# A change to a kernel

A Trainium2 kernel in raw Bass. Each change is traced through the code before it is run; then its result is given, and at the end why.

## The inputs

From the reference program:

~~~python
D_MODEL = 1024
BATCH = 1
SEQ = 128
DEPTH = 1
DEC_BATCH = 1
DEC_SEQ = 512
PAST_LEN = 128
GRID_W = 64
RMS_EPS = 1e-6
DN_HEADS = 8
DN_DK = 128
DN_DV = 128
DN_WK = DN_HEADS * DN_DK
DN_WV = DN_HEADS * DN_DV
DN_CONV = 3
DN_CHUNK = 64
NA_HEADS = 8
NA_HD = 64
NA_W = NA_HEADS * NA_HD
NA_KR = 8
NA_KC = 16
NA_QCB = 16
NA_SLAB = 32
NA_NCB = GRID_W // NA_QCB
FFN_HIDDEN = -(-8 * D_MODEL // (3 * 256)) * 256
OFF_Z = 2 * DN_WK + DN_WV
OFF_BETA = OFF_Z + DN_WV
OFF_A = OFF_BETA + 2 * DN_HEADS
OFF_NA = OFF_A + 2 * DN_HEADS
OFF_GATE = OFF_NA + 3 * NA_W
N_IN = OFF_GATE + 2 * D_MODEL
kernel_name = 'hybrid_deltanet_natten_dit_step'
_drawn_inputs = setup_inputs
def setup_inputs(seed: int = 0) -> dict:
    key = jax.random.key(seed)
    ks = jax.random.split(key, 26)
    f32 = jnp.float32
    D = D_MODEL
    def nrm(k, shape, s):
        return jax.random.normal(k, shape, f32) * s
    dt = jnp.exp(jax.random.uniform(ks[13], (DEPTH, 2, DN_HEADS), f32, math.log(1e-3), math.log(1e-1)))
    return {
        'x_prompt': nrm(ks[0], (BATCH, SEQ, D), 1.0),
        'x_sample': nrm(ks[1], (DEC_BATCH, DEC_SEQ, D), 1.0),
        'c': nrm(ks[2], (DEC_BATCH, D), 1.0),
        'cache_na_k': nrm(ks[3], (DEC_BATCH, DEPTH, PAST_LEN, NA_HEADS, NA_HD), 1.0),
        'cache_na_v': nrm(ks[4], (DEC_BATCH, DEPTH, PAST_LEN, NA_HEADS, NA_HD), 1.0),
        'state_dn': nrm(ks[5], (DEC_BATCH, DEPTH, 2, DN_HEADS, DN_DK, DN_DV), DN_DK ** -0.5),
        'c_ctx': nrm(ks[6], (D,), 1.0),
        'w_ada': nrm(ks[7], (DEPTH, D, 6 * D), 0.5 * D ** -0.5),
        'b_ada': nrm(ks[8], (DEPTH, 6 * D), 0.02),
        'norm1_g': 1.0 + nrm(ks[9], (DEPTH, D), 0.02),
        'w_in': nrm(ks[10], (DEPTH, D, N_IN), D ** -0.5),
        'dn_conv': nrm(ks[11], (DEPTH, DN_CONV, 2 * DN_WK + DN_WV), DN_CONV ** -0.5),
        'dn_a_log': jnp.log(jax.random.uniform(ks[12], (DEPTH, 2, DN_HEADS), f32, 1.0, 16.0)),
        'dn_dt_bias': dt + jnp.log(-jnp.expm1(-dt)),
        'dn_norm_g': 1.0 + nrm(ks[14], (DEPTH, DN_DV), 0.02),
        'w_pa': nrm(ks[15], (DEPTH, DN_WV, D), DN_WV ** -0.5),
        'na_qnorm_g': 1.0 + nrm(ks[16], (DEPTH, NA_HD), 0.02),
        'na_knorm_g': 1.0 + nrm(ks[17], (DEPTH, NA_HD), 0.02),
        'na_rpb': nrm(ks[18], (DEPTH, NA_HEADS, 2 * NA_KR - 1, 2 * NA_KC - 1), 0.1),
        'w_pb': nrm(ks[19], (DEPTH, NA_W, D), NA_W ** -0.5),
        'w_out': nrm(ks[20], (DEPTH, D, D), D ** -0.5),
        'norm2_g': 1.0 + nrm(ks[21], (DEPTH, D), 0.02),
        'ffn_w1': nrm(ks[22], (DEPTH, D, FFN_HIDDEN), D ** -0.5),
        'ffn_w3': nrm(ks[23], (DEPTH, D, FFN_HIDDEN), D ** -0.5),
        'ffn_w2': nrm(ks[24], (DEPTH, FFN_HIDDEN, D), FFN_HIDDEN ** -0.5),
    }
def setup_inputs(seed=0):
    import zlib
    import numpy as np
    out = dict(_drawn_inputs(seed))
    spreads = {}
    factors = {'cache_na_k': 5.32,
     'cache_na_v': 3.913,
     'state_dn': 6.653,
     'dn_norm_g': 26.873,
     'na_qnorm_g': 8.0,
     'na_knorm_g': 8.21,
     'na_rpb': 64.0,
     'norm2_g': 8.0}
    for name, (base, spread) in spreads.items():
        noise = np.random.default_rng([zlib.crc32(name.encode()), seed]).standard_normal(out[name].shape)
        drawn = base * np.exp(spread * noise) if base else spread * noise
        out[name] = jnp.asarray(drawn.astype(out[name].dtype))
    for name, factor in factors.items():
        out[name] = (out[name] * factor).astype(out[name].dtype)
    return out
~~~

## The kernel

This version passes the check below. Parts that the changes do not touch are left out, as marked.

~~~python
from contextlib import ExitStack
import numpy as np
import concourse.bass as bass
from concourse import mybir
F32 = mybir.dt.float32
F32R = mybir.dt.float32r
ACT = mybir.ActivationFunctionType
ALU = mybir.AluOpType
AX = mybir.AxisListType
ds = bass.ds
P = 128
D = 1024
KD = D // P
CTX, LAT = 128, 512
TOK = LAT + CTX
NT = TOK // P
CT = LAT // P
EPS = 1e-6
H, DK = 8, 128
U = 2 * NT
# ... lines 21 to 23 left out
NA_H, NA_D = 8, 64
NA_W = NA_H * NA_D
# ... lines 26 to 30 left out
KP = NA_W // P
GRID_W, ROWS = 64, 8
KR, KC = 8, 16
# ... lines 34 to 38 left out
LE, GE, GT, LT, ID, ONE = range(6)
# ... lines 40 to 58 left out
class Steps:
    def __init__(self, sem, names):
        self.sem, self.names, self.at = sem, names, {n: i + 1 for i, n in enumerate(names)}
# ... lines 62 to 67 left out
    def value(self, turn, name):
        return (turn + 1) * self.n + self.at[name]
def wait_apart(e, passed, *waits):
    values = [value if isinstance(value, int) else e.to_reg(value) for _, value in waits]
    e.wait_ge(passed, 1)
    for (sem, _), value in zip(waits, values):
# ... lines 74 to 85 left out
def act_steps():
    names = ["decay", "silu q", "silu k", "silu v", "square", "norm", "kq", "k rows", "L diag", "L pairs", "P5", "Y5", "P6", "Y6"]
    for s in range(NT):
        if s:
            names += [f"qs {s} {d}" for d in "fb"]
# ... lines 91 to 98 stand in the diff
    for n in (1, 2, 3, 4):
        names += [f"P{n}", f"X{n}", f"XT{n}"]
    names += ["X64", "XT diag", "Y5", "XT64", "P6", "Y6"]
# ... lines 102 to 131 left out
def build(nc, A):
    top = ExitStack()
    with top:
        def sb(name, shape, stack=top, dtype=F32):
            return stack.enter_context(nc.sbuf_tensor(name, shape, dtype))
        def sem(name):
            return top.enter_context(nc.semaphore(name))
        sq_c = sb("sq_c", [P, 6, P])
# ... lines 140 to 147 left out
        oT = sb("oT", [P, H, TOK])
        naT = sb("naT", [P, KP, TOK])
        W = sb("W", [P, 4, KD, P])
        ps = top.enter_context(nc.psum_tensor("ps", [P, 8, 512], F32))
# ... lines 152 to 158 stand in the diff
        w_in = A["w_in"][0].rearrange("(k p) n -> p k n", p=P)
        w_ada = A["w_ada"][0].rearrange("(k p) n -> p k n", p=P)
# ... lines 161 to 171 left out
        rms_done = sem("rms_done")
        rstd_done = sem("rstd_done")
        xn_done = sem("xn_done")
        h_done = sem("h_done")
        ada_mm = sem("ada_mm")
        ada_row = sem("ada_row")
        ada_out = sem("ada_out")
# ... lines 179 to 184 stand in the diff
        prm_done = sem("prm_done")
        zero_done = sem("zero_done")
        ld_w = {k: sem(f"ld_w_{k}") for k in "qkvz"}
        strip = {k: sem(f"strip_{k}") for k in "qkvz"}
        raw = {k: sem(f"raw_{k}") for k in "qkv"}
        conv_part = sem("conv_part")
        bk_part = sem("bk_part")
# ... lines 192 to 199 stand in the diff
        pe_dn = Steps(sem("pe_dn"), pe_steps())
        act_dn = Steps(sem("act_dn"), act_steps())
        dve_dn = Steps(sem("dve_dn"), dve_steps())
        pool_dn = Steps(sem("pool_dn"), POOL_STEPS)
        ld_fq = [sem(f"ld_fq{j}") for j in range(3)]
# ... lines 205 to 256 left out
        WA = sb("WA", [P, 4, KD, P], work)
        start = work.enter_context(ExitStack())
        xin = sb("xin", [P, NT, D], start)
        rows = sb("rows", [P, 2, P], start)
        sqx = sb("sqx", [P, 2, TOK], start)
        rstd = sb("rstd", [P, TOK], start)
        rms = sb("rms", [P, TOK], start)
        wba = sb("wba", [P, KD, 4 * H], start)
        ba = sb("ba", [P, NT, 4 * H], start)
# ... lines 266 to 294 stand in the diff
        Pc = sb("Pc", [P, U, 32], dn)
        Yc = sb("Yc", [P, U, 32], dn)
        XTd = sb("XTd", [P, U, P], dn)
        X64 = sb("X64", [P, U, 64], dn)
# ... lines 299 to 309 stand in the diff
        orm = sb("orm", [P, NT], dn)
        orn = sb("orn", [P, NT], dn)
        dn.close()
        na = work.enter_context(ExitStack())
        fq = WA[:, :, :, :].rearrange("p s k c -> p (s k c)")[:, 0:KP * TOK].rearrange("p (s c) -> p s c", s=KP)
        fk = W[:, :, :, :].rearrange("p s k c -> p (s k c)")[:, 0:KP * TOK].rearrange("p (s c) -> p s c", s=KP)
        fv = sb("fv", [P, KP, TOK], na)
        qkv = sb("qkv", [P, 3, NT, NA_W], na)
# ... lines 318 to 366 left out
        SEG = ((0, LAT), (LAT, CTX))
# ... lines 368 to 377 left out
        def _(e):
            e.dma_start(sq_c[:, :, :], A["squares"].rearrange("p (a b) -> p a b", a=6)).then_inc(ld_const, 16)
            e.dma_start(lv_c[:, :, :], A["levels"].rearrange("p (a b) -> p a b", b=32)).then_inc(ld_const, 16)
            e.dma_start(rows[0:48, 0, :], A["b_ada"][0].rearrange("(r c) -> r c", c=P)).then_inc(ld_vec, 16)
            e.dma_start(rows[48:56, 0, :], A["norm1_g"][0].rearrange("(r c) -> r c", c=P)).then_inc(ld_vec, 16)
            e.dma_start(rows[56:64, 0, :], A["norm2_g"][0].rearrange("(r c) -> r c", c=P)).then_inc(ld_vec, 16)
            e.dma_start(rows[64:65, 0, :], A["dn_norm_g"]).then_inc(ld_vec, 16)
            e.dma_start(rows[65:73, 0, :], A["c"][0].rearrange("(r c) -> r c", c=P)).then_inc(ld_vec, 16)
            e.dma_start(rows[73:81, 0, :], A["c_ctx"].rearrange("(r c) -> r c", c=P)).then_inc(ld_vec, 16)
            e.dma_start(rows[0:72, 1, :], A["dn_conv"][0].rearrange("t (r c) -> (t r) c", c=P)).then_inc(ld_vec, 16)
# ... lines 388 to 390 left out
            e.dma_start(alog[:, :], A["dn_a_log"].rearrange("o d h -> o (d h)").partition_broadcast(P)).then_inc(ld_ba, 16)
            e.dma_start(dtb[:, :], A["dn_dt_bias"].rearrange("o d h -> o (d h)").partition_broadcast(P)).then_inc(ld_ba, 16)
            e.dma_start(wba[:, :, :], w_in[:, :, OFF_BETA:OFF_BETA + 4 * H]).then_inc(ld_ba, 16)
            for s in range(4):
                e.dma_start(WA[:, s, :, :], w_ada[:, :, s * P:(s + 1) * P]).then_inc(ld_wa[s], 16)
            with e.Fori(1, 4) as i:
                for s in range(4):
                    if s % 2 == 0:
                        e.wait_ge(ada_mm, i * 2 + (s // 2 - 1))
                    e.dma_start(WA[:, s, :, :], w_ada[:, :, ds((i * 4 + s) * P, P)]).then_inc(ld_wa[s], 16)
# ... lines 401 to 403 left out
            def head(h, more):
                for d in range(2):
                    e.wait_ge(pe_dn.sem, pe_dn.value(h - 1, f"ks {NT - 1} b"))
                    e.wait_ge(dve_dn.sem, dve_dn.value(h - 1, f"S {NT - 2} b"))
                    e.dma_start(S[:, d, :], A["state_dn"][0, 0, d, ds(h, 1), :, :].rearrange("o k v -> k (o v)")).then_inc(ld_S, 16)
                e.wait_ge(strip["z"], h + 1)
                e.dma_start(W[:, slot["z"], :, :], w_in[:, :, ds(OFF_Z + h * P, P)]).then_inc(ld_w["z"], 16)
                if more:
                    for kind in "qkv":
                        off = "qkv".index(kind) * D
                        e.wait_ge(strip[kind], h + 1)
                        e.dma_start(W[:, slot[kind], :, :], w_in[:, :, ds(off + (h + 1) * P, P)]).then_inc(ld_w[kind], 16)
                for s in range(4):
                    e.wait_ge(pe_dn.sem, pe_dn.value(h - 1, "ada rows"))
                    e.dma_start(WA[:, s, :, :], w_ada[:, :, ds((16 + h * 4 + s) * P, P)]).then_inc(ld_wa[s], 16)
                def extra_in(j):
                    e.wait_ge(strip_e, h * NE + (j + 1))
# ... lines 421 to 446 stand in the diff
            e.dma_start(rpb_dram[0:1, 32 + NA_H * RPB:], zrow[:, :]).then_inc(rpb_pad, 16)
            e.dma_start(rpb_dram[0:1, 32:32 + NA_H * RPB], A["na_rpb"][0].rearrange("h a b -> (h a b)").unsqueeze(0)).then_inc(rpb_pad, 16)
# ... lines 449 to 451 left out
            e.dma_start(rpb_rows_dram[:, :].rearrange("c (r x) -> r c x", x=3 * KC), shifted).then_inc(rpb_rows, 16)
            e.wait_ge(dve_dn.sem, dve_dn.value(H - 1, "o out"))
            e.wait_ge(act_dn.sem, act_dn.value(H - 1, "ada"))
            e.wait_ge(pe_dn.sem, pe_dn.value(H - 1, "turn o"))
            e.wait_ge(pool_dn.sem, pool_dn.value(H - 1, "A"))
            e.dma_start(fv[:, :, :], ext_dram[2 * KP:3 * KP, :, :].rearrange("s p c -> p s c")).then_inc(ld_fq[2], 16)
# ... lines 458 to 463 left out
            def bias_in(p, hh):
                for r in range(ROWS):
                    src = rpb_rows_dram[:, ds(((2 * p + hh) * (2 * KR - 1) + KR - 1 - r) * 3 * KC, ROWS * 3 * KC)]
                    e.dma_start(bias[r * KC:(r + 1) * KC, hh, :, :], src.rearrange("c (r x) -> c r x", r=ROWS)).then_inc(ld_bias[hh], 16)
# ... lines 468 to 470 left out
            e.dma_start(A["new_v"][0, 0].rearrange("t h d -> t (h d)"), qkv[:, 2, CT, :]).then_inc(st_v, 16)
# ... lines 472 to 474 left out
            def merge_in(f, i):
                w, k = merge_w[i]
                e.dma_start(W[:, i, 0:k, :], w[:, :, ds((2 * f + i // 2) * P, P)]).then_inc(ld_m[i], 16)
# ... lines 478 to 480 left out
            def pair(p, more):
                following = e.snap(p + 1) if more else None
                e.wait_ge(dve_na.sem, dve_na.value(p, "k rows"))
                e.dma_start(A["new_k"][0, 0].rearrange("t h d -> t (h d)")[:, ds(p * P, P)], krow_n[:, CT, :]).then_inc(st_k, 16)
# ... lines 485 to 491 left out
            e.wait_ge(st_k, 16 * KP + 16)
# ... lines 493 to 553 left out
        def _(e):
# ... lines 555 to 557 left out
            e.transpose(ps[:, 0, 128:200], rows[0:72, 1, :], sq_c[0:72, ID, 0:72]).then_inc(vec_turned, 1)
# ... lines 559 to 584 left out
            e.wait_ge(ada_row, 10)
# ... lines 586 to 602 stand in the diff
                for b, (a, n) in enumerate(SEG):
                    m = e.matmul(ps[:, b, 0:n], W[:, slot[kind], k, :], hT[:, k, a:a + n], start=k == 0, stop=k == KD - 1, skip_group_check=True)
# ... lines 605 to 638 stand in the diff
                    for b, (a, n) in enumerate(SEG):
# ... lines 640 to 645 stand in the diff
                for d in range(2):
# ... lines 647 to 657 stand in the diff
                        m = e.matmul(ps[:, 7, 256 + w * NT + t:257 + w * NT + t], sqkq[:, t, w, :], sq_c[:, ONE, 0:1], start=True, stop=True, skip_group_check=True)
                pe_dn.done(m, "norm")
                for t in range(NT):
                    m = e.matmul(ps[:, 5 + t // 2, (t % 2) * 256:(t % 2) * 256 + 256], kq[:, t, 0, :], kq[:, t, :, :], start=True, stop=True, skip_group_check=True)
                pe_dn.done(m, "kq")
                wait(act_dn, "decay")
                wait(act_dn, "silu v")
                for w in range(2):
                    for t in range(NT):
                        at = 1 + t * P + (t == CT)
                        src = kq[:, t, 0, :] if w == 0 else conv[:, 2, at:at + P]
                        dst = ps[:, 2 + w, t * P:(t + 1) * P] if t < CT else ps[:, 4, w * P:(w + 1) * P]
                        m = e.transpose(dst, src, IDN)
# ... lines 671 to 692 stand in the diff
                    else:
                        wait(act_dn, "P5")
                    for u in range(U):
                        m = e.matmul(ps[:, 6, u * 32:(u + 1) * 32], XTd[:, u, :], Pc[:, u, :], start=True, stop=True, skip_group_check=True)
                    pe_dn.done(m, f"Y{n}")
                filler(fill, 2)
                wait_apart(e, vec_out, (act_dn.sem, act_dn.value(h, "Y5")), (dve_dn.sem, dve_dn.value(h, "Y5")))
                for u in range(U):
                    lo, hi, d = (0, 64, 0) if u < NT else (64, 0, 1)
# ... lines 702 to 708 stand in the diff
                    c = (u % NT) * 64
                    m = e.matmul(ps[lo:lo + 64, 2 + d, c:c + 64], P6c[hi:hi + 64, u, :], XT[hi:hi + 64, u, hi:hi + 64], start=True, stop=True, skip_group_check=True)
# ... lines 711 to 713 left out
                wait(pool_dn, "kd")
# ... lines 715 to 744 left out
                filler(zfill, 99)
                wait(act_dn, f"v {NT - 1} f")
                for s in (0, 2):
                    for n in (s, s + 1):
# ... lines 749 to 758 stand in the diff
                pe_dn.done(m, "ada")
# ... lines 760 to 765 left out
                head(h, True)
            head(H - 1, False)
            e.wait_ge(act_dn.sem, act_dn.value(H - 1, "ada"))
            e.wait_ge(dve_dn.sem, dve_dn.value(H - 1, "o out"))
            for j in range(3):
                e.wait_ge(ld_fq[j], 16)
                for t in range(NT):
                    n = j * NT + t
                    if n >= 4:
                        e.wait_ge(proj_out, n - 3)
                    for s in range(KP):
# ... lines 777 to 779 left out
            e.sem_inc(pe_na.sem, pe_na.n)
            def pair(p):
                def wait(steps, name, turn=p):
                    e.wait_ge(steps.sem, steps.value(turn, name))
                def score(i):
                    hh, c = UNITS[i]
                    tiles, at, _ = key_tiles(c)
# ... lines 787 to 795 left out
                wait(dve_na, "k rows")
# ... lines 797 to 809 left out
                wait(act_na, "v rows")
                for i, (hh, c) in enumerate(UNITS):
                    tiles, at, _ = key_tiles(c)
# ... lines 813 to 889 left out
            for s in range(2):
                e.sem_inc(y_turned[s], 1)
# ... lines 892 to 909 left out
        def _(e):
# ... lines 911 to 913 left out
            e.activation(cols[:, CONV:CONV + 72], ps[:, 0, 128:200], ACT.Copy).then_inc(vec_out, 1)
            for t in range(NT):
                for j in range(2):
                    n = 2 * t + j
                    e.wait_ge(x_turned, n + 1)
                    e.activation(xT[:, 4 * j:4 * j + 4, t * P:(t + 1) * P], ps[:, 1 + n % 4, :].rearrange("p (k c) -> p k c", k=4), ACT.Copy).then_inc(x_out, 1)
# ... lines 920 to 925 left out
            e.wait_ge(zero_done, 1)
            for b, (a, n) in enumerate(SEG):
                m = e.activation(rms[:, a:a + n], ps[:, 5 + b, 0:n], ACT.Sqrt, bias=epsc[:, 0:1], scale=1.0 / D)
            m.then_inc(rms_done, 1)
            e.sem_inc(ada_row, 2)
            with e.Fori(0, 4) as i:
# ... lines 932 to 939 stand in the diff
            e.activation(sp[:, 2, :, :], sp[:, 1, :, :], ACT.Exp, scale=-1.0).then_inc(ba_act, 1)
            e.wait_ge(ba_act, 3)
            e.activation(sp[:, 1, :, :], sp[:, 2, :, :], ACT.Ln, bias=1.0).then_inc(ba_act, 1)
            bet = ba[:, :, 0:2 * H].rearrange("p t (d h) -> p t d h", d=2)
            e.wait_ge(ba_dve, 1)
# ... lines 945 to 972 stand in the diff
                def wait(steps, name, turn=h):
                    e.wait_ge(steps.sem, steps.value(turn, name))
# ... lines 975 to 982 left out
                for kind in "qkv":
                    j = "qkv".index(kind)
                    wait(dve_dn, f"conv {kind}")
# ... lines 986 to 991 left out
                    act_dn.done(m, f"silu {kind}")
                wait(act_dn, "silu k")
# ... lines 994 to 999 stand in the diff
                m = e.activation(nrm[:, 1, :], ps[:, 7, 256 + NT:256 + 2 * NT], ACT.Sqrt, bias=epsc[:, 1:2], scale=float(DK))
# ... lines 1001 to 1007 left out
                wait(pool_dn, "kd", h - 1)
# ... lines 1009 to 1013 left out
                for p, c, u in ((0, 32, 0), (64, 96, 0), (32, 0, NT), (96, 64, NT)):
                    m = e.activation(LNTp[p:p + 32, u:u + NT, c:c + 32], LNT[p:p + 32, u:u + NT, c:c + 32], ACT.Copy)
                act_dn.done(m, "L pairs")
                if more:
# ... lines 1018 to 1024 stand in the diff
                act_dn.done(e.activation(Yc[:, :, :], ps[:, 6, 0:U * 32].rearrange("p (u c) -> p u c", u=U), ACT.Copy), "Y5")
# ... lines 1026 to 1032 stand in the diff
                    tile = ((CT, CT), (0, 3), (1, 2), (2, 1), (3, 0))[s]
                    if s:
# ... lines 1035 to 1053 left out
                e.wait_ge(strip["z"], h + 2)
# ... lines 1055 to 1057 left out
                wait(pe_dn, "ada rows")
                wait(pe_dn, "ada", h - 1)
# ... lines 1060 to 1064 left out
                wait(act_dn, "o square")
                act_dn.done(e.activation(orm[:, :], oss[:, :], ACT.Sqrt, bias=epsc[:, 0:1], scale=1.0 / DK), "o norm")
# ... lines 1067 to 1074 stand in the diff
            e.wait_ge(dve_dn.sem, dve_dn.value(H - 1, "o out"))
            e.wait_ge(pe_dn.sem, pe_dn.value(H - 1, "turn o"))
            e.wait_ge(pool_dn.sem, pool_dn.value(H - 1, "A"))
            for j in range(3):
                for t in range(NT):
                    n = j * NT + t
                    e.wait_ge(proj_mm, n + 1)
                    e.activation(qkv[:, j, t, :], ps[:, n % 4, :], ACT.Copy).then_inc(proj_out, 1)
                    if j < 2:
# ... lines 1084 to 1086 left out
                        e.activation(nsq[:, n % 2, :], qkv[:, j, t, :], ACT.Square).then_inc(nsq_done, 1)
# ... lines 1088 to 1092 left out
            e.sem_inc(act_na.sem, act_na.n)
            def pair(p):
                def wait(steps, name, turn=p):
                    e.wait_ge(steps.sem, steps.value(turn, name))
# ... lines 1097 to 1120 left out
            e.wait_ge(act_na.sem, act_na.value(KP - 1, "out"))
            e.wait_ge(dve_na.sem, dve_na.value(KP - 1, f"P {NU - 1}"))
# ... lines 1123 to 1126 left out
            with e.Fori(0, KD // 2) as f:
                for i in range(2):
                    e.wait_ge(ld_g[i], f * 32 + 32)
                    e.wait_ge(dve_mg.sem, dve_mg.value(f - 1, f"yB{i}"))
                    for g in range(2):
                        blocks = gates[:, i, g, 0:LAT].rearrange("p (b r c) -> p r b c", b=CT, c=KC)
# ... lines 1133 to 1150 left out
            for k in range(KD):
# ... lines 1152 to 1156 left out
                e.activation(h_part[0][:, k, :], h2[:, k % 2, :], ACT.Copy).then_inc(h_hi, 1)
            def silu(q, f):
# ... lines 1159 to 1163 left out
            def hid_big(q, f):
                e.wait_ge(hid_done, f + (KH * q + 2))
                e.activation(a_part[0][:, ds(f, 1), :].rearrange("p o c -> p (o c)"), hid, ACT.Copy).then_inc(a_hi, 1)
            def y_out(g, s):
# ... lines 1168 to 1170 left out
                e.activation(yo[:, s, CT, :], ps[:, 2 * s + 1, 0:P], ACT.Copy).then_inc(y_done[s], 1)
            e.sem_inc(silu_done, 1)
            for s in range(2):
                e.sem_inc(y_done[s], 1)
                e.sem_inc(st_y[s], 32)
# ... lines 1176 to 1195 left out
                y_out(KD // 2 - 1, s)
        @block.vector
# ... lines 1198 to 1203 stand in the diff
            e.wait_ge(ada_mm, 9)
            b = cols[:, B_ADA:B_ADA + 16].unsqueeze(2).to_broadcast([P, 16, 2])
            e.tensor_tensor(mods[:, 0:16, :], ps[:, 7, 0:32].rearrange("p (s c) -> p s c", s=16), b, ALU.add).then_inc(ada_out, 1)
            e.wait_ge(ada_out, 1)
            e.scalar_tensor_tensor(gain1[:, :, :], mods[:, 8:16, :], 1.0, cols[:, N1:N1 + 8].unsqueeze(2).to_broadcast([P, KD, 2]), ALU.add, ALU.mult).then_inc(gain_done, 1)
# ... lines 1209 to 1211 left out
            for k in range(KD):
                e.tensor_tensor(hT[:, k, :], xT[:, k, :], rstd[:, :], ALU.mult).then_inc(xn_done, 1)
                e.wait_ge(xn_done, k + 1)
# ... lines 1215 to 1224 stand in the diff
            e.wait_ge(ba_act, 4)
            e.tensor_tensor(sp[:, 2, :, :], sp[:, 3, :, :], sp[:, 1, :, :], ALU.add).then_inc(ba_dve, 1)
            e.wait_ge(ba_dve, 3)
            e.tensor_scalar(sp[:, 0, :, :], sp[:, 2, :, :], -1.0, None, ALU.mult).then_inc(ba_dve, 1)
            e.wait_ge(ba_dve, 4)
            e.tensor_tensor(sp[:, 3, :, :], sp[:, 0, :, :], alog[:, :].unsqueeze(1).to_broadcast([P, NT, 2 * H]), ALU.mult).then_inc(ba_dve, 1)
            e.wait_ge(ba_dve, 5)
            pu = params[:, :, :, :].rearrange("p h k (d t) -> p h k d t", d=2)
            for d in range(2):
                m = e.tensor_copy(pu[:, :, G, d, :].rearrange("p h t -> p t h"), sp[:, 3, :, d * H:(d + 1) * H])
            m.then_inc(ba_dve, 1)
            e.wait_ge(prm_done, 1)
# ... lines 1237 to 1249 stand in the diff
                def wait(steps, name, turn=h):
                    e.wait_ge(steps.sem, steps.value(turn, name))
# ... lines 1252 to 1254 left out
                wait(pool_dn, "kd", h - 1)
# ... lines 1256 to 1260 left out
                for kind in "qkv":
                    j = "qkv".index(kind)
                    e.wait_ge(raw[kind], h + 1)
                    if kind == "v":
                        wait(pe_dn, "turn k v", h - 1)
                    else:
                        wait(act_dn, f"silu {kind}", h - 1)
                    e.tensor_scalar(conv[:, j, 1:1 + w], raws[:, j, 1:1 + w], taps[:, 1, j:j + 1], None, ALU.mult).then_inc(conv_part, 1)
                    e.wait_ge(conv_part, h * 6 + 2 * j + 1)
                    e.scalar_tensor_tensor(conv[:, j, 1:1 + w], raws[:, j, 0:w], taps[:, 0, j:j + 1], conv[:, j, 1:1 + w], ALU.mult, ALU.add).then_inc(conv_part, 1)
# ... lines 1271 to 1288 left out
                wait(act_dn, "kq")
# ... lines 1290 to 1316 left out
                done(e.tensor_copy(X64[96:128, NT:U, 32:64], Xc[96:128, NT:U, :]), "X64")
# ... lines 1318 to 1391 left out
            def pair(p):
                def wait(steps, name, turn=p):
                    e.wait_ge(steps.sem, steps.value(turn, name))
# ... lines 1395 to 1406 left out
                for i in range(NU + 1):
                    if i < NU:
# ... lines 1409 to 1411 left out
                        add = bm[:, hh, c if c < CT else 0, lo:hi]
# ... lines 1413 to 1510 left out
        def _(e):
# ... lines 1512 to 1517 left out
                def wait(steps, name, turn=h):
                    e.wait_ge(steps.sem, steps.value(turn, name))
# ... lines 1520 to 1530 left out
                pool_dn.done(e.tensor_tensor(typed(kd[:, :, :]), krow[:, :, :].unsqueeze(1).to_broadcast([P, 2, NT, P]), per_unit(EK), ALU.mult), "kd")
# ... lines 1532 to 1538 left out
            e.wait_ge(act_dn.sem, act_dn.value(H - 1, "ada"))
# ... lines 1540 to 1545 left out
            def pair(p):
                for hh in range(2):
                    e.wait_ge(ld_bias[hh], p * (16 * ROWS) + 16 * ROWS)
                    e.wait_ge(dve_na.sem, dve_na.value(p - 1, f"max {NU // 2 * (hh + 1) - 1}"))
                    for c in range(CT):
                        tiles, at, _ = key_tiles(c)
# ... lines 1552 to 1578 left out
~~~

## The check

Each version is built for the chip and then run in the instruction-level simulator with its race detector on. The run must end, and the outputs must be finite and agree with the reference within bounds. A version can fail by a data race, a semaphore race, a deadlock, NaN or inf, wrong values, a read of memory that it has not written, or a refusal by the build. The simulator fills memory that was never written with NaN and refuses most reads of bytes that still belong to an earlier tile.

## Change 1, to the kernel above

~~~diff
--- before.py
+++ after.py
@@ -91,8 +91,8 @@
         names += [f"v {s} {d}" for d in "fb"]
         names += [f"state {d}" for d in "fb"] if not s else []
     return names + ["silu z", "ada rows", "o square", "o norm", "ada"]
-NE = 4
-assert NE * (H - 1) * P == 3 * NA_W + 2 * D
+NE, NE_LAST = 3, 7
+assert (NE * (H - 1) + NE_LAST) * P == 3 * NA_W + 2 * D
 def dve_steps():
     names = ["prm", "taps", "conv q", "conv k", "conv v", "1/norm", "beta", "-beta", "v rows", "kv ctx", "L", "L diag"]
     names += ["P0", "X0", "XT0"]
@@ -152,7 +152,7 @@
         mid = top.enter_context(ExitStack())
         hT = sb("hT", [P, KD, TOK], mid)
         WE = naT[:, 2:4, :].rearrange("p a c -> p (a c)")[:, 0:D].rearrange("p (k c) -> p k c", k=KD)
-        stage = naT[:, 0:2, :]
+        stage = naT[:, 0, :]
         IDN = sq_c[:, ID, :]
         ONES = sq_c[:, ONE, :]
         B_ADA, N1, N2, DNG, CONV = 0, 48, 56, 64, 65
@@ -179,6 +179,8 @@
         gain_done = sem("gain_done")
         ld_ba = sem("ld_ba")
         ba_mm = sem("ba_mm")
+        ba_T = sem("ba_T")
+        ba_turned = sem("ba_turned")
         ba_act = sem("ba_act")
         ba_dve = sem("ba_dve")
         cum_mm = sem("cum_mm")
@@ -192,8 +194,8 @@
         ld_e = sem("ld_e")
         strip_e = sem("strip_e")
         e_out = sem("e_out")
-        st_e = [sem(f"st_e{i}") for i in range(2)]
-        ext_dram = nc.dram_tensor("ext_dram", (NE * (H - 1), P, TOK), F32)
+        st_e = sem("st_e")
+        ext_dram = nc.dram_tensor("ext_dram", (NE * (H - 1) + NE_LAST, P, TOK), F32)
         ld_S = sem("ld_S")
         st_S = sem("st_S")
         slot = {"q": 0, "k": 1, "v": 2, "z": 3}
@@ -266,29 +268,35 @@
         alog = sb("alog", [P, 2 * H], start)
         dtb = sb("dtb", [P, 2 * H], start)
         sp = sb("sp", [P, 4, NT, 2 * H], start)
+        baT = sb("baT", [4 * H, TOK], start)
         arow0 = sb("arow0", [2, 16 * P], start)
         start.close()
         dn = work.enter_context(ExitStack())
+        kq = sb("kq", [P, NT, 2, P], dn)
+        zs = sb("zs", [P, TOK], dn)
+        sqkq = sb("sqkq", [P, NT, 2, P], dn)
+        krow = sb("krow", [P, NT, P], dn)
+        vrow = sb("vrow", [P, NT, P], dn)
+        kd = sb("kd", [P, U, P], dn)
+        gm = sb("gm", [P, U, P], dn)
+        dt = sb("dt", [P, U, P], dn)
+        LNT = sb("LNT", [P, U, P], dn)
+        Sc = sb("Sc", [P, 2, P], dn)
+        rr = sb("rr", [P, 2, P], dn)
+        vn = sb("vn", [P, 2, P], dn)
+        tq = sb("tq", [P, 2, P], dn)
+        ob = sb("ob", [P, 2, NT, P], dn)
         prm = sb("prm", [P, NPRM, U], dn)
         arow = sb("arow", [2, 4 * P], dn)
         taps = sb("taps", [P, 3, 3], dn)
         raws = sb("raws", [P, 3, TOK + 4], dn)
         conv = sb("conv", [P, 3, TOK + 4], dn)
-        kq = sb("kq", [P, NT, 2, P], dn)
-        zs = sb("zs", [P, TOK], dn)
-        sqkq = sb("sqkq", [P, NT, 2, P], dn)
         nrm = sb("nrm", [P, 2, NT], dn)
         rn = sb("rn", [P, 2, NT], dn)
         bk = sb("bk", [P, 2, U], dn)
-        krow = sb("krow", [P, NT, P], dn)
-        vrow = sb("vrow", [P, NT, P], dn)
-        kd = sb("kd", [P, U, P], dn)
-        gm = sb("gm", [P, U, P], dn)
-        dt = sb("dt", [P, U, P], dn)
         dtm = dt
         kqs = sqkq
         AT = gm
-        LNT = sb("LNT", [P, U, P], dn)
         LNTd = sb("LNTd", [P, U, P], dn)
         LNTp = sb("LNTp", [P, U, P], dn)
         Xc = sb("Xc", [P, U, 32], dn)
@@ -299,11 +307,6 @@
         P6c = sb("P6c", [P, U, 64], dn)
         XT = sb("XT", [P, U, P], dn)
         S = sb("S", [P, 2, P], dn)
-        Sc = sb("Sc", [P, 2, P], dn)
-        rr = sb("rr", [P, 2, P], dn)
-        vn = sb("vn", [P, 2, P], dn)
-        tq = sb("tq", [P, 2, P], dn)
-        ob = sb("ob", [P, 2, NT, P], dn)
         osum = sb("osum", [P, NT, P], dn)
         osq, osc = ob[:, 0, :, :], ob[:, 1, :, :]
         oss = sb("oss", [P, NT], dn)
@@ -421,26 +424,27 @@
                     e.dma_start(WE, w_in[:, :, ds(OFF_NA + (h * NE + j) * P, P)]).then_inc(ld_e, 16)
                 def extra_store(j):
                     e.wait_ge(e_out, h * NE + (j + 2))
-                    e.dma_start(ext_dram[ds(h * NE + j, 1), :, :].rearrange("o p c -> p (o c)"), stage[:, j % 2, :]).then_inc(st_e[j % 2], 16)
-                if more:
-                    extra_in(0)
-                    for j in (1, 2, 3):
-                        extra_in(j)
-                        extra_store(j - 1)
+                    e.dma_start(ext_dram[ds(h * NE + j, 1), :, :].rearrange("o p c -> p (o c)"), stage).then_inc(st_e, 16)
+                if not more:
+                    e.wait_ge(st_e, 16 * 3 * KP + 16)
+                    e.dma_start(fk, ext_dram[KP:2 * KP, :, :].rearrange("s p c -> p s c")).then_inc(ld_fq[1], 16)
+                n = NE if more else NE_LAST
+                extra_in(0)
+                for j in range(1, n):
+                    extra_in(j)
+                    extra_store(j - 1)
+                if not more:
+                    e.wait_ge(pe_dn.sem, pe_dn.value(H - 1, "ada rows"))
+                    e.dma_start(fq, ext_dram[0:KP, :, :].rearrange("s p c -> p s c")).then_inc(ld_fq[0], 16)
                 for d in range(2):
                     e.wait_ge(act_dn.sem, act_dn.value(h, f"state {'fb'[d]}"))
                     e.dma_start(A["new_state"][0, 0, d, ds(h, 1), :, :].rearrange("o k v -> k (o v)"), Sc[:, d, :]).then_inc(st_S, 16)
-                if more:
-                    extra_store(3)
+                extra_store(n - 1)
             e.wait_ge(ada_mm, 9)
             with e.Fori(0, H - 1) as h:
                 head(h, True)
             head(H - 1, False)
-            for i in range(2):
-                e.wait_ge(st_e[i], 16 * NE // 2 * (H - 1) + 16)
-            e.dma_start(fk, ext_dram[KP:2 * KP, :, :].rearrange("s p c -> p s c")).then_inc(ld_fq[1], 16)
-            e.wait_ge(pe_dn.sem, pe_dn.value(H - 1, "ada rows"))
-            e.dma_start(fq, ext_dram[0:KP, :, :].rearrange("s p c -> p s c")).then_inc(ld_fq[0], 16)
+            e.wait_ge(st_e, 16 * (NE * (H - 1) + NE_LAST) + 16)
             e.wait_ge(st_S, 16 * 2 * H + 32)
             e.wait_ge(zrow_done, 1)
             e.dma_start(rpb_dram[0:1, 0:32], zrow[:, :]).then_inc(rpb_pad, 16)
@@ -586,17 +590,6 @@
             for c in range(16):
                 m = e.transpose(ps[:, 7, 2 * c:2 * c + 2], arow0[0:2, c * P:(c + 1) * P], sq_c[0:2, ID, 0:2])
             m.then_inc(ada_mm, 1)
-            e.wait_ge(h_done, KD)
-            e.wait_ge(ld_ba, 48)
-            for t in range(NT):
-                for k in range(KD):
-                    m = e.matmul(ps[:, 1, t * 32:(t + 1) * 32], hT[:, k, t * P:(t + 1) * P], wba[:, k, :], start=k == 0, stop=k == KD - 1, skip_group_check=True)
-            m.then_inc(ba_mm, 1)
-            e.wait_ge(ba_dve, 6)
-            gl = sp[:, 3, :, :]
-            for n, (mat, d) in enumerate(((LE, 0), (GE, 1), (GT, 0), (LT, 1), (ONE, 0), (ONE, 1))):
-                m = e.matmul(ps[:, 2, n * 40:(n + 1) * 40], sq_c[:, mat, :], gl[:, :, d * H:(d + 1) * H], start=True, stop=True, skip_group_check=True)
-            m.then_inc(cum_mm, 1)
             def strip_mm(kind, k, h1):
                 if k == 0:
                     e.wait_ge(ld_w[kind], h1 * 16)
@@ -605,34 +598,36 @@
                 if k == KD - 1:
                     m.then_inc(strip[kind], 1)
             e.wait_ge(vec_out, 1)
-            for kind, before in (("q", None), ("k", "q"), ("v", "k")):
-                if before:
-                    e.wait_ge(raw[before], 1)
+            e.wait_ge(ld_ba, 48)
+            e.wait_ge(rms_done, 1)
+            for k in range(KD):
+                e.wait_ge(h_done, k + 1)
+                strip_mm("q", k, 1)
+                for b, (a, n) in enumerate(SEG):
+                    m = e.matmul(ps[0:4 * H, 5 + b, 0:n], wba[:, k, :], hT[:, k, a:a + n], start=k == 0, stop=k == KD - 1, skip_group_check=True)
+            m.then_inc(ba_mm, 1)
+            for kind, before in (("k", "q"), ("v", "k")):
+                e.wait_ge(raw[before], 1)
                 for k in range(KD):
                     strip_mm(kind, k, 1)
+                    if kind == "k" and k == 2:
+                        e.wait_ge(ba_T, 1)
+                        for t in range(NT):
+                            m = e.transpose(ps[:, 7, 64 + t * 32:96 + t * 32], baT[:, t * P:(t + 1) * P], sq_c[0:4 * H, ID, 0:4 * H])
+                        m.then_inc(ba_turned, 1)
+                    if kind == "v" and k == 3:
+                        e.wait_ge(ba_dve, 6)
+                        gl = sp[:, 3, :, :]
+                        for n, (mat, d) in enumerate(((LE, 0), (GE, 1), (GT, 0), (LT, 1), (ONE, 0), (ONE, 1))):
+                            m = e.matmul(ps[:, 2, n * 40:(n + 1) * 40], sq_c[:, mat, :], gl[:, :, d * H:(d + 1) * H], start=True, stop=True, skip_group_check=True)
+                        m.then_inc(cum_mm, 1)
             e.sem_inc(strip_e, 1)
             e.sem_inc(pe_dn.sem, pe_dn.n)
             def head(h, more):
                 def wait(steps, name, turn=h):
                     e.wait_ge(steps.sem, steps.value(turn, name))
-                fill = [(kind, k) for kind in ("k", 1, "v", 2) for k in range(KD)] if more else []
+                fill = [(kind, k) for kind in (("k", 1, "v") if more else (2, 3, 4, 5)) for k in range(KD)]
                 zfill = [("z", k) for k in range(KD)]
-                def filler(queue, n=1):
-                    for _ in range(min(n, len(queue))):
-                        kind, k = queue.pop(0)
-                        if k == 0:
-                            if kind == "z" and not more:
-                                e.wait_ge(e_out, h * NE + 1)
-                            elif kind == "v":
-                                e.wait_ge(e_out, h * NE + 3)
-                            elif kind in ("k", "z"):
-                                e.wait_ge(e_out, h * NE + (2 if kind == "k" else 4))
-                            else:
-                                e.wait_ge(raw[{1: "k", 2: "v"}[kind]], h + 2)
-                        if kind in (1, 2):
-                            extra_mm(kind, k)
-                        else:
-                            strip_mm(kind, k, h + 1 if kind == "z" else h + 2)
                 def extra_mm(j, k):
                     if k == 0:
                         e.wait_ge(ld_e, h * (16 * NE) + 16 * (j + 1))
@@ -640,6 +635,19 @@
                         m = e.matmul(ps[:, b, 0:n], WE[:, k, :], hT[:, k, a:a + n], start=k == 0, stop=k == KD - 1, skip_group_check=True)
                     if k == KD - 1:
                         m.then_inc(strip_e, 1)
+                def filler(queue, n=1):
+                    for _ in range(min(n, len(queue))):
+                        kind, k = queue.pop(0)
+                        if k == 0:
+                            before = {"k": 1, "v": 2} if more else {2: 2, 3: 3, 4: 4, 5: 5, "z": 6}
+                            if kind in before:
+                                e.wait_ge(e_out, h * NE + (before[kind] + 1))
+                            else:
+                                e.wait_ge(raw[{1: "k", "z": "v"}[kind]], h + 2)
+                        if isinstance(kind, int):
+                            extra_mm(kind, k)
+                        else:
+                            strip_mm(kind, k, h + 1 if kind == "z" else h + 2)
                 wait(pool_dn, "g mask")
                 wait(dve_dn, "o out", h - 1)
                 wait(act_dn, "ada", h - 1)
@@ -647,11 +655,13 @@
                     e.matmul(ps[:, 2 + d, :], sq_c[:, (GT, LT)[d], :], gm[:, d * NT:d * NT + CT, :], start=True, stop=True)
                     m = e.matmul(ps[:, 4, d * P:(d + 1) * P], sq_c[:, (GT, LT)[d], :], gm[:, d * NT + CT, :], start=True, stop=True, skip_group_check=True)
                 pe_dn.done(m, "dt")
-                if more:
-                    e.wait_ge(e_out, h * NE + 1)
-                    e.wait_ge(raw["v"], h + 1)
-                    for k in range(KD):
+                e.wait_ge(e_out, h * NE + 1)
+                e.wait_ge(raw["v"], h + 1)
+                for k in range(KD):
+                    if more:
                         strip_mm("q", k, h + 2)
+                    else:
+                        extra_mm(0, k)
                 wait(act_dn, "square")
                 for w in range(2):
                     for t in range(NT):
@@ -671,22 +681,24 @@
                 pe_dn.done(m, "turn k v")
                 if more:
                     e.wait_ge(raw["q"], h + 2)
-                    for k in range(KD):
-                        extra_mm(0, k)
+                else:
+                    e.wait_ge(e_out, h * NE + 2)
+                for k in range(KD):
+                    extra_mm(0 if more else 1, k)
                 wait(act_dn, "L diag")
                 wait(dve_dn, "L diag")
                 for u in range(U):
                     m = e.matmul(ps[:, 5, u * 32:(u + 1) * 32], LNTd[:, u, :], lv_c[:, 2 * len(LEVELS), :], start=True, stop=True, skip_group_check=True)
                 pe_dn.done(m, "P0")
                 for n in range(1, 6):
-                    filler(fill, (3, 2, 3)[(2 * n - 2) % 3])
+                    filler(fill, 2 if more else (3, 2, 3)[(2 * n - 2) % 3])
                     wait(dve_dn, f"X{n - 1}")
                     if n == 5:
                         wait(act_dn, "L pairs")
                     for u in range(U):
                         m = e.matmul(ps[:, 5, u * 32:(u + 1) * 32], (LNTd if n < 5 else LNTp)[:, u, :], Xc[:, u, :], start=True, stop=True, skip_group_check=True)
                     pe_dn.done(m, f"P{n}")
-                    filler(fill, (3, 2, 3)[(2 * n - 1) % 3])
+                    filler(fill, 2 if more else (3, 2, 3)[(2 * n - 1) % 3])
                     wait(dve_dn, f"XT{n - 1}")
                     if n < 5:
                         wait(dve_dn, f"P{n}")
@@ -702,7 +714,7 @@
                     c = (u % NT) * 64
                     m = e.matmul(ps[hi:hi + 64, 5 + d, c:c + 64], LNT[lo:lo + 64, u, hi:hi + 64], X64[lo:lo + 64, u, :], start=True, stop=True, skip_group_check=True)
                 pe_dn.done(m, "P6")
-                filler(fill, 3)
+                filler(fill, 2 if more else 3)
                 wait_apart(e, vec_out, (act_dn.sem, act_dn.value(h, "P6")), (dve_dn.sem, dve_dn.value(h, "P6")))
                 for u in range(U):
                     lo, hi, d = (0, 64, 0) if u < NT else (64, 0, 1)
@@ -749,10 +761,9 @@
                         e.wait_ge(ld_wa[n], h * 16 + 80)
                     m = ada_rows(ps[0:2, 4, s * P:(s + 2) * P], s)
                 pe_dn.done(m, "ada rows")
-                if more:
-                    wait(act_dn, "silu z")
-                    for k in range(KD):
-                        extra_mm(3, k)
+                wait(act_dn, "silu z")
+                for k in range(KD):
+                    extra_mm((NE if more else NE_LAST) - 1, k)
                 wait_apart(e, vec_out, (act_dn.sem, act_dn.value(h, "ada rows")), (dve_dn.sem, dve_dn.value(h, f"o {NT - 1} b")))
                 for s in range(4):
                     m = e.transpose(ps[:, 7, 272 + 2 * s:274 + 2 * s], arow[0:2, s * P:(s + 1) * P], sq_c[0:2, ID, 0:2])
@@ -932,8 +943,19 @@
                 for s in range(2):
                     e.wait_ge(ada_mm, i * 2 + (s + 1))
                     e.activation(arow0[0:2, ds(i * 4 * P + s * 2 * P, 2 * P)], ps[0:2, 3 + s, 0:2 * P], ACT.Copy).then_inc(ada_row, 1)
+            def raw_out(kind, h1):
+                j = "qkv".index(kind)
+                e.wait_ge(strip[kind], h1)
+                e.activation(raws[:, j, 1:1 + LAT], ps[:, 0, :], ACT.Copy)
+                e.activation(raws[:, j, 2 + LAT:2 + TOK], ps[:, 1, 0:CTX], ACT.Copy).then_inc(raw[kind], 1)
             e.wait_ge(ld_ba, 48)
             e.activation(alog[:, :], alog[:, :], ACT.Exp).then_inc(ba_act, 1)
+            e.wait_ge(ba_mm, 1)
+            for b, (a, n) in enumerate(SEG):
+                m = e.activation(baT[:, a:a + n], ps[0:4 * H, 5 + b, 0:n], ACT.Copy)
+            m.then_inc(ba_T, 1)
+            e.wait_ge(zero_done, 2)
+            raw_out("q", 1)
             e.wait_ge(ba_dve, 1)
             e.activation(sp[:, 1, :, :], sp[:, 0, :, :], ACT.Abs).then_inc(ba_act, 1)
             e.wait_ge(ba_act, 2)
@@ -945,28 +967,21 @@
             pu = params[:, :, :, :].rearrange("p h k (d t) -> p h k d t", d=2)
             for d in range(2):
                 e.activation(pu[:, :, BETA, d, :].rearrange("p h t -> p t h"), bet[:, :, d, :], ACT.Sigmoid)
+            raw_out("k", 1)
             e.wait_ge(cum_mm, 1)
             for n in range(6):
                 kind, d = (EG, EG, EK, EK, GL, GL)[n], n % 2
                 src = ps[:, 2, n * 40:(n + 1) * 40].rearrange("p (t h) -> p t h", h=H)
                 m = e.activation(pu[:, :, kind, d, :].rearrange("p h t -> p t h"), src, ACT.Exp)
             m.then_inc(prm_done, 1)
-            def raw_out(kind, h1):
-                j = "qkv".index(kind)
-                e.wait_ge(strip[kind], h1)
-                e.activation(raws[:, j, 1:1 + LAT], ps[:, 0, :], ACT.Copy)
-                e.activation(raws[:, j, 2 + LAT:2 + TOK], ps[:, 1, 0:CTX], ACT.Copy).then_inc(raw[kind], 1)
             def extra_out(j, h):
                 e.wait_ge(strip_e, h * NE + (j + 2))
-                e.wait_ge(st_e[j % 2], h * (16 * NE // 2) + 16 * (j // 2) + 16)
+                e.wait_ge(st_e, h * (16 * NE) + 16 * (j + 1))
                 blocks = ps[:, 0, :].rearrange("p (r b c) -> p b r c", r=ROWS, c=KC)
-                e.activation(stage[:, j % 2, 0:LAT].rearrange("p (b r c) -> p b r c", b=CT, c=KC), blocks, ACT.Copy)
-                e.activation(stage[:, j % 2, LAT:TOK], ps[:, 1, 0:CTX], ACT.Copy).then_inc(e_out, 1)
-            e.wait_ge(zero_done, 2)
-            for kind in "qkv":
-                raw_out(kind, 1)
-            for i in range(2):
-                e.sem_inc(st_e[i], 16)
+                e.activation(stage[:, 0:LAT].rearrange("p (b r c) -> p b r c", b=CT, c=KC), blocks, ACT.Copy)
+                e.activation(stage[:, LAT:TOK], ps[:, 1, 0:CTX], ACT.Copy).then_inc(e_out, 1)
+            raw_out("v", 1)
+            e.sem_inc(st_e, 16)
             e.sem_inc(e_out, 1)
             e.sem_inc(act_dn.sem, act_dn.n)
             def head(h, more):
@@ -994,6 +1009,8 @@
                 act_dn.done(e.activation(sqkq[:, :, :, :], kq[:, :, :, :], ACT.Square), "square")
                 if more:
                     raw_out("q", h + 2)
+                else:
+                    extra_out(0, h)
                 wait(pe_dn, "norm")
                 wait(pe_dn, "kq")
                 e.activation(nrm[:, 0, :], ps[:, 7, 256:256 + NT], ACT.Sqrt, bias=epsc[:, 0:1], scale=1.0)
@@ -1018,7 +1035,9 @@
                     extra_out(0, h)
                     raw_out("k", h + 2)
                     extra_out(1, h)
-                    raw_out("v", h + 2)
+                else:
+                    for j in (1, 2, 3, 4):
+                        extra_out(j, h)
                 wait(pe_dn, "P5")
                 act_dn.done(e.activation(Pc[:, :, :], ps[:, 5, 0:U * 32].rearrange("p (u c) -> p u c", u=U), ACT.Copy), "P5")
                 wait(pe_dn, "Y5")
@@ -1026,7 +1045,9 @@
                 wait(pe_dn, "P6")
                 act_dn.done(e.activation(P6c[64:128, 0:NT, :], ps[64:128, 5, 0:NT * 64].rearrange("p (u c) -> p u c", u=NT), ACT.Copy), "P6")
                 if more:
-                    extra_out(2, h)
+                    raw_out("v", h + 2)
+                else:
+                    extra_out(5, h)
                 wait(pe_dn, "Y6")
                 act_dn.done(e.activation(XT[0:64, 0:NT, 64:128], ps[0:64, 2, 0:NT * 64].rearrange("p (u c) -> p u c", u=NT), ACT.Copy), "Y6")
                 for s in range(NT):
@@ -1067,8 +1088,7 @@
                 wait(pe_dn, "ada")
                 m = e.activation(mods[:, ds(16 + h * 4, 4), :], ps[:, 7, 272:280].rearrange("p (s c) -> p s c", s=4), ACT.Copy)
                 act_dn.done(m, "ada")
-                if more:
-                    extra_out(3, h)
+                extra_out((NE if more else NE_LAST) - 1, h)
             with e.Fori(0, H - 1) as h:
                 head(h, True)
             head(H - 1, False)
@@ -1198,6 +1218,13 @@
         def _(e):
             e.memset(epsc[:, 0:1], EPS)
             e.memset(epsc[:, 1:2], DK * EPS).then_inc(zero_done, 1)
+            e.memset(raws[:, :, :], 0.0).then_inc(zero_done, 1)
+            e.memset(LNTd[:, :, :], 0.0)
+            e.memset(LNTp[:, :, :], 0.0)
+            e.memset(XTd[:, :, :], 0.0)
+            e.memset(XT[:, :, :], 0.0)
+            e.memset(X64[:, :, :], 0.0)
+            e.memset(conv[:, :, :], 0.0).then_inc(zero_done, 1)
             e.wait_ge(rms_done, 1)
             e.reciprocal(rstd[:, :], rms[:, :]).then_inc(rstd_done, 1)
             e.wait_ge(vec_out, 1)
@@ -1215,10 +1242,10 @@
                 for b, (a, n) in enumerate(SEG):
                     m = e.tensor_scalar(hT[:, k, a:a + n], hT[:, k, a:a + n], gain1[:, k, b:b + 1], mods[:, k, b:b + 1], ALU.mult, ALU.add)
                 m.then_inc(h_done, 1)
-            e.wait_ge(ba_mm, 1)
+            e.wait_ge(ba_turned, 1)
             e.wait_ge(ld_ba, 48)
-            e.tensor_copy(ba[:, :, :], ps[:, 1, 0:NT * 32].rearrange("p (t c) -> p t c", t=NT))
-            e.tensor_tensor(sp[:, 0, :, :], ps[:, 1, 0:NT * 32].rearrange("p (t c) -> p t c", t=NT)[:, :, 2 * H:4 * H], dtb[:, :].unsqueeze(1).to_broadcast([P, NT, 2 * H]), ALU.add).then_inc(ba_dve, 1)
+            e.tensor_copy(ba[:, :, :], ps[:, 7, 64:64 + NT * 32].rearrange("p (t c) -> p t c", t=NT))
+            e.tensor_tensor(sp[:, 0, :, :], ps[:, 7, 64:64 + NT * 32].rearrange("p (t c) -> p t c", t=NT)[:, :, 2 * H:4 * H], dtb[:, :].unsqueeze(1).to_broadcast([P, NT, 2 * H]), ALU.add).then_inc(ba_dve, 1)
             e.wait_ge(ba_dve, 1)
             e.tensor_scalar(sp[:, 3, :, :], sp[:, 0, :, :], 0.0, None, ALU.max).then_inc(ba_dve, 1)
             e.wait_ge(ba_dve, 2)
@@ -1237,13 +1264,6 @@
             e.tensor_scalar(params[:, :, NEG_EG, :], params[:, :, EG, :], -1.0, None, ALU.mult).then_inc(prm_done, 1)
             e.wait_ge(prm_done, 2)
             e.wait_ge(cum_mm, 1)
-            e.memset(raws[:, :, :], 0.0).then_inc(zero_done, 1)
-            e.memset(LNTd[:, :, :], 0.0)
-            e.memset(LNTp[:, :, :], 0.0)
-            e.memset(XTd[:, :, :], 0.0)
-            e.memset(XT[:, :, :], 0.0)
-            e.memset(X64[:, :, :], 0.0)
-            e.memset(conv[:, :, :], 0.0).then_inc(zero_done, 1)
             e.wait_ge(zero_done, 3)
             e.sem_inc(dve_dn.sem, dve_dn.n)
             def head(h, more):
~~~

### Trace

1. The hunks, in order.
   - `NE, NE_LAST = 3, 7`, with a new assert.
   - `stage` shrinks to `naT[:, 0, :]`.
   - Semaphores `ba_T` and `ba_turned` are new; the two `st_e` become one; `ext_dram` gets 28 strips.
   - `baT` joins `start`, and the `dn` buffers are reordered.
   - Sync: three strips per head, seven in the last; the `fk` and `fq` loads move into the last head.
   - PE prologue: the beta/a projection is merged with strip "q" in banks 5/6, then turned into bank 7; the cumulative matmuls move into strip "v".
   - PE heads: fill lists, e_out and raw waits, extra strips in the last head.
   - ACT prologue: `baT` copies, with `raw_out` spread out. ACT heads: `extra_out` moved, now also run in the last head, once at its very end.
   - DVE: memsets moved to the top; `ba` is read from bank 7.

2. Strip count: 3*7 + 7 = 28, and 28*128 = 3584 = 3*512 + 2048. Head 7 covers strips 21..27 and the DRAM tensor holds 28. The assert holds.

3. Do the early memsets hit live `start` bytes? Per partition, `start` is xin 20480, rows 1024, sqx 5120, rstd 2560, rms 2560, wba 1024, ba 640, alog 64, dtb 64, sp 1280, baT 2560, arow0 8192, which sums to 45568. The new front of `dn` is kq 5120, zs 2560, sqkq 5120, krow 2560, vrow 2560, kd, gm, dt and LNT 5120 each, Sc, rr, vn and tq 1024 each, ob 5120, which sums to 47616. `raws`, `conv`, `LNTd`, `LNTp`, `XTd`, `XT` and `X64` all lie beyond that, so the memsets touch none of the start buffers. The `dn` total is unchanged and stays the larger, so space is not at issue.

4. Prologue PSUM. Banks 5/6 held the rms sums that ACT reads before `rms_done`; PE now has `e.wait_ge(rms_done, 1)`. Each of banks 0, 1, 5 and 6 carries one accumulation group, so no group's start flag clears another's bits. Output `ps[0:32, ...]` comes from `wba[:, k, :]` with 32 columns, which is legal. `hT[:, k]` is guarded by `h_done, k + 1`. The transposes turn [32,128] of `baT` into [128,32] with a 32x32 identity. In bank 7 DVE's read of 0:32 precedes `ada_out`, hence `gain_done`, hence `h_done`. Ordered.

5. Can the prologue deadlock? PE finishes "q", giving `ba_mm`. ACT copies `baT`, giving `ba_T`, waits `zero_done` 2 (early on DVE), and runs `raw_out("q")`. PE runs "k", at k=2 `ba_T` is 1, giving `ba_turned`. DVE makes `ba_dve` 1. ACT goes on through the softplus to the Sigmoid and `raw_out("k")`. DVE reaches `ba_dve` 6 after `ba_act` 4, so PE passes at "v" k=3 and raises `cum_mm`; ACT then runs the Exps and `raw_out("v")`. No cycle. `raws` is zeroed before ACT writes it, by the wait for 2.

6. Strip semaphores. `strip_e` and `e_out` begin at 1, `st_e` at 16. For h=0, j=0: `extra_in` needs strip_e 1, `extra_out` needs strip_e 2 and st_e 16, and the store needs e_out 2. For h=3, j=1: out needs strip_e 12 and st_e 176, which is ten stores (0..9) plus the seed. For h=7, j=6: strip_e 29, st_e 448, e_out 29; the final wait is 16*28+16 = 464. Each store follows an out that waited for the preceding store, so only one is in flight and the count is unambiguous; the danger of two DMAs sharing a semaphore, described in the Trainium skill's "DMA: Bandwidth & Descriptors", is absent.

7. PE fill with `more`: 24 items, ten fills of 2, then 2 and 2, which is 24. "k" waits for out 0, 1 for raw k, "v" for out 1, "z" for raw v. In the last head there are 32 items: 27 in the loop, then 2 and 3. Strip 2 waits e_out 24 (out 1), strip 5 waits 27 (out 4), z waits 28 (out 5). Strip 4 ends at item 24, inside the fill before P5, so ACT's `extra_out(4)`, placed before its wait for P5, can finish. Strip 5 ends after P6, and ACT's `extra_out(5)` follows P6. No deadlock.

8. Early loads. `fk` covers 2560 floats of `W`, slots q, k and half of v; slot z starts at 3072. Sync has passed `strip["z"]` >= 8, which follows head 7's v strip on PE. `fq` over `WA` waits for "ada rows" of head 7. The stored strips 0..11 are covered by st_e 208. Both are ordered.

9. Banks 0/1 at the end of head 7. PE runs `extra_mm(6, k)` into `ps[:, 0]` and `ps[:, 1]`. ACT performs `act_dn.done(m, "ada")` and only afterwards `extra_out((NE if more else NE_LAST) - 1, h)`, whose activations read `ps[:, 0, :]` and `ps[:, 1, 0:CTX]` and raise e_out to 29. Which PE wait covers that read? In heads 0..6 the next head's `e.wait_ge(e_out, h * NE + 1)` does. After head 7 PE has `e.wait_ge(act_dn.sem, act_dn.value(H - 1, "ada"))`, then dve "o out", then `e.wait_ge(ld_fq[j], 16)`.

10. Are those enough? "ada" is raised before `extra_out(6)`, so it says nothing of it. "o out" is DVE work with no printed link to `e_out`. `ld_fq[0]` formerly followed waits on all stores; now the `fq` load depends on st_e 208 and PE's "ada rows", long before strip 6. For n = 0 and n = 1 the `if n >= 4` wait on `proj_out` does not apply. ACT later reads projections from `ps[:, n % 4, :]`, so n=0 goes to bank 0 and n=1 to bank 1. PE can therefore write bank 0 while ACT still reads strip 27 there. The inner lines 777 to 779 and the "turn o" lines 760 to 765 are left out; the printed waits do not name `e_out`. The old last head ran no extra strip, so it had no such read.

11. Other end-of-head accesses: the `fv` load still waits st_e 464, so strips 8..11 are in DRAM, and later `naT` writes follow it through `ld_fq[2]`. That path does not protect j=0.

12. Weighing. Prologue, memory layout, counts and fill schedules close. The open fault is the PSUM conflict between PE's first projection writes and ACT's read of the last strip. The Trainium skill's "PSUM — Partial Sum Buffer" says that a TensorE write beside a ScalarE access of the same bank and quadrant is a collision. The last ACT step that PE waits for is the very "ada" that comes just before the read, so the two are unordered in any case. The forecast is a data race on bank 0 or 1 after the last head.

Verdict before the run: it fails with a data race (chance of passing: 7 in 100).

### Result

The version failed with a data race.

~~~text
PsumBankConflict: PSUM bank conflict (core 0): PE WRITE(ps) and the earlier Activation READ(ps) both use PSUM bank 0, partitions 0-31, and nothing orders them: the earlier instruction is Activation instruction #604 and engine PE is only synchronized with Activation instructions through #603.
Prior Instruction I-4134 : ACT Activation wait:S[st_e]>=448 out=[dt.float32@naT_set:[[2560, 128], [1, 512]]] in=[dt.float32@ps_set:[[4096, 128], [16, 4], [64, 8], [1, 16]], 0, 1, 0] func=ActivationFunctionType.Copy 
Current Instruction I-2060 :  PE Matmult wait:S[ld_fq0]>=16 out=[dt.float32@ps_set:[[4096, 128], [1, 128]]] in=[dt.float32@sq_c_set+512:[[768, 128], [1, 128]], dt.float32@WA_set:[[4096, 128], [1, 128]]] start_tensor_calc=True stop_tensor_calc=True is_transpose=True tile_size=(128, 128) tile_position=(0, 0) 
~~~

## Trying a fix

Step 10 found this fault. Activation #604, waiting `st_e` >= 448, is the first copy of `extra_out(6, 7)` and reads bank 0; the PE transpose, waiting `ld_fq0` >= 16, writes there, ordered only through #603. PE needs the final `e_out` count, 3 * 7 + 7 + 1 = 29, which also covers the bank 1 read.

~~~diff
--- before.py
+++ after.py
@@ -779,4 +779,5 @@
             e.wait_ge(act_dn.sem, act_dn.value(H - 1, "ada"))
             e.wait_ge(dve_dn.sem, dve_dn.value(H - 1, "o out"))
+            e.wait_ge(e_out, NE * (H - 1) + NE_LAST + 1)
             for j in range(3):
                 e.wait_ge(ld_fq[j], 16)
~~~

ACT raises `e_out` to 29 on its second copy, after its read of bank 0, so PE starts the projection only when both banks are free. ACT needs PE's strip 27 and store 26 for that, both issued before PE stops here, so no cycle arises. The remaining risk is a second fault later, since the reordered `dn` buffers lie under `fv`, `qkv` and other buffers whose guards are partly left out. Chance of passing: 84 in 100.

The patched version passed the check.

The run confirms that the wait closes the unordered read and that the simulator finds nothing after it; the patched version was not run on a chip. It cures the fault and gives up only the overlap of the first bank 0 transposes with the bank 1 copy. In the forecast, "both issued before PE stops here" is false for store 26: Sync issues it, and nothing orders it before PE's stop. Its own gate is `e_out` 28, so there is still no cycle.

## Why change 1 failed

The deciding rule is that two engines using one PSUM bank in the same 32-partition quadrant need an order between them. "PSUM — Partial Sum Buffer" says that a TensorE write overlapping a ScalarE read of one bank and quadrant raises a collision and mostly gives the reader wrong data. A chip would be harmed whenever the two overlap. Before the change the last head ran no extra strip, so the wait for "ada" was enough.

The trace in hindsight. Steps 9 and 10 decided it; both hold on the pair, the bank and the missing wait.

One side remark in step 10 is false: the `fq` load depends on "ada rows", "long before strip 6". That gate is the PE step directly before strip 6, and Sync issues the load only after `extra_in(6)` and `extra_store(5)`, the latter waiting for `e_out` 28. The verdict does not depend on it.

The recounted values hold: 45568 and 47616 bytes, 24 and 32 fill items, 176, 208, 448 and 464. The pass of the patched version, with one added wait, settles the prologue, early memsets, fill order and early loads for the simulator. Step 10 noted the left-out inner projection lines; the message shows that no wait there covers the bank 0 read.

To carry over. When a PSUM read is added after the last step that another engine waits for, check the exit from the loop as well as the next trip: the wait that guards the bank inside the loop may have no counterpart after it.
